# A change to a kernel

A Trainium2 kernel in raw Bass. Each change is traced through the code before it is run; then its result is given, and at the end why.

## The inputs

From the reference program:

~~~python
D_MODEL = 1024
BATCH = 1
SEQ = 256
DEPTH = 1
DEC_BATCH = 8
DEC_SEQ = 8
PAST_LEN = 2048
PAGE_SIZE = 128
N_META = 16
RET_HEADS = 4
RET_DK = D_MODEL // RET_HEADS
RET_DV = 2 * RET_DK
RET_CHUNK = 128
CONV_CH = D_MODEL
CONV_WIDTH = 31
N_EXPERTS = 16
N_GROUPS = 4
EXPERTS_PER_GROUP = N_EXPERTS // N_GROUPS
TOP_K = 2
D_EXPERT = D_MODEL
ROPE_BASE = 10000.0
LN_EPS = 1e-5
N_Q = RET_HEADS * RET_DK
N_K = RET_HEADS * RET_DK
N_V = RET_HEADS * RET_DV
N_G = RET_HEADS * RET_DV
N_GLU = 2 * CONV_CH
N_MERGE = 2 * D_MODEL
N_IN = N_Q + N_K + N_V + N_G + N_GLU + N_MERGE
SPLITS = (N_Q, N_Q + N_K, N_Q + N_K + N_V, N_Q + N_K + N_V + N_G,
          N_Q + N_K + N_V + N_G + CONV_CH, N_Q + N_K + N_V + N_G + N_GLU,
          N_Q + N_K + N_V + N_G + N_GLU + D_MODEL)
kernel_name = "retention_conformer_conv_grouped_moe_deepnorm_step"
_drawn_inputs = setup_inputs
def setup_inputs(seed: int = 0) -> dict:
    key = jax.random.key(seed)
    ks = jax.random.split(key, 24)
    f32 = jnp.float32
    beta = (8.0 * DEPTH) ** -0.25
    nrm = lambda k_, shp: jax.random.normal(k_, shp, dtype=f32)
    col_scale = jnp.ones((N_IN,), f32).at[N_Q + N_K:N_Q + N_K + N_V].set(beta)
    return {
        "x_prompt": nrm(ks[0], (BATCH, SEQ, D_MODEL)),
        "x_sample": nrm(ks[1], (DEC_BATCH, DEC_SEQ, D_MODEL)),
        "state_ret": 0.1 * nrm(ks[2], (DEPTH, DEC_BATCH, RET_HEADS, RET_DK, RET_DV)),
        "state_conv": 0.5 * nrm(ks[3], (DEPTH, DEC_BATCH, CONV_WIDTH - 1, CONV_CH)),
        "meta_tokens": nrm(ks[4], (N_META, D_MODEL)),
        "w_in": nrm(ks[5], (DEPTH, D_MODEL, N_IN)) * (D_MODEL ** -0.5) * col_scale,
        "b_in": 0.02 * nrm(ks[6], (DEPTH, N_IN)),
        "w_ret_o": nrm(ks[7], (DEPTH, N_V, D_MODEL)) * (N_V ** -0.5) * beta,
        "conv_w": nrm(ks[8], (DEPTH, CONV_WIDTH, CONV_CH)) * (CONV_WIDTH ** -0.5),
        "conv_b": 0.02 * nrm(ks[9], (DEPTH, CONV_CH)),
        "conv_ln_g": 1.0 + 0.02 * nrm(ks[10], (DEPTH, CONV_CH)),
        "conv_ln_b": 0.02 * nrm(ks[11], (DEPTH, CONV_CH)),
        "w_conv_o": nrm(ks[12], (DEPTH, CONV_CH, D_MODEL)) * (CONV_CH ** -0.5) * beta,
        "b_conv_o": 0.02 * nrm(ks[13], (DEPTH, D_MODEL)),
        "w_out": nrm(ks[14], (DEPTH, D_MODEL, D_MODEL)) * (D_MODEL ** -0.5) * beta,
        "ln1_g": 1.0 + 0.02 * nrm(ks[15], (DEPTH, D_MODEL)),
        "ln1_b": 0.02 * nrm(ks[16], (DEPTH, D_MODEL)),
        "ln2_g": 1.0 + 0.02 * nrm(ks[17], (DEPTH, D_MODEL)),
        "ln2_b": 0.02 * nrm(ks[18], (DEPTH, D_MODEL)),
        "w_router": nrm(ks[19], (D_MODEL, N_EXPERTS)) * (D_MODEL ** -0.5),
        "b_router": 0.01 * nrm(ks[20], (N_EXPERTS,)),
        "w_gate": nrm(ks[21], (DEPTH, N_EXPERTS, D_MODEL, D_EXPERT)) * (D_MODEL ** -0.5),
        "w_up": nrm(ks[22], (DEPTH, N_EXPERTS, D_MODEL, D_EXPERT)) * (D_MODEL ** -0.5),
        "w_down": nrm(ks[23], (DEPTH, N_EXPERTS, D_EXPERT, D_MODEL)) * (D_EXPERT ** -0.5) * beta,
    }
def setup_inputs(seed=0):
    import zlib
    import numpy as np
    out = dict(_drawn_inputs(seed))
    spreads = {}
    factors = {'conv_ln_g': 4.014,
     'conv_ln_b': 8.0,
     'b_conv_o': 3.886,
     'ln2_g': 8.191,
     'ln2_b': 8.308,
     'b_router': 2.851}
    for name, (base, spread) in spreads.items():
        noise = np.random.default_rng([zlib.crc32(name.encode()), seed]).standard_normal(out[name].shape)
        drawn = base * np.exp(spread * noise) if base else spread * noise
        out[name] = __import__('jax').numpy.asarray(drawn.astype(out[name].dtype))
    for name, factor in factors.items():
        out[name] = (out[name] * factor).astype(out[name].dtype)
    return out
~~~

## The kernel

This version passes the check below. Parts that the changes do not touch are left out, as marked.

~~~python
import numpy as np
import concourse.bass as bass
from concourse import mybir
from contextlib import ExitStack
D = 1024
KT = D // 128
H = 4
DK, DV = 256, 512
NB, NI = 8, 8
NS = NB * NI
NM, SEQ = 16, 256
NP = NM + SEQ
T = NS + NP
TT = 112
NT = T // TT
CW = 31
EL = NB * (CW - 1 + NI)
EXT = EL + CW - 1 + NP
NE, NG, EG = 16, 4, 4
CAP = 96
PAST = 2048
EPS = 1e-5
ALPHA = 2.0 ** 0.25
OFF = dict(q=0, k=D, v=2 * D, g=4 * D, ua=6 * D, ub=7 * D, mr=8 * D, mc=9 * D)
ATT_W = [T - i * TT for i in range(NT)]
ATT_AT = [0, ATT_W[0], ATT_W[0] + ATT_W[1]]
HQ, HKP, HKS, HGAM, HS = 0, NS, NS + NT, NS + NT + NB, NS + NT + NB + 1
TB = {}
# ... lines 29 to 34 left out
TBW = _at
VUB, VUA, VG, VCB, VCW = 0, 2, 4, 8, 10
NV = VCW + 2 * CW
VQK = NV
NVQ = NV + 4
# ... lines 40 to 53 left out
    def put(name, a):
        tab[:a.shape[0], TB[name][0]:TB[name][1]] = a
# ... lines 56 to 76 left out
    def __init__(self, before, names, times=1):
# ... lines 78 to 95 left out
    def uses_after(self):
        return [u + p * self.times for u, p in zip(self.uses0, self.per)]
    def done(self, name, it=0):
        return it * self.n + (self.base + self.at[name] + 1)
    def start(self, it=0):
        return it * self.n + self.base
    def used(self, name, it=0):
        b = self.bank[name]
        return it * self.per[b] + (self.uses0[b] + self.local[name])
    def emptied(self, name, it=0):
        b = self.bank[name]
        return it * self.per[b] + self.uses0[b]
def at_least(eng, sem, value):
    if not isinstance(value, int) or value > 0:
        eng.wait_ge(sem, value)
def alone(eng, waits_met):
    eng.sem_inc(waits_met, 1)
class Units:
    def __init__(self, before, n, times, last, tail):
        self.base = before.base + before.n * before.times if before else 0
        self.n, self.times, self.last, self.tail = n, times, last, tail
    def idx(self, u, it=0):
        return it * self.n + (self.base + u)
def program(nc, x_prompt, x_sample, state_ret, state_conv, meta_tokens, w_in, b_in, w_ret_o, conv_w, conv_b,
# ... lines 120 to 124 left out
    ALU, ACT, AX = mybir.AluOpType, mybir.ActivationFunctionType, mybir.AxisListType
# ... lines 126 to 128 left out
    with ctx:
        base = [(nc.sbuf_base + 31) // 32 * 32]
        high = [0]
        def sb(name, shape, dt=f32):
            size = 4 * int(np.prod(shape[1:]))
            t = nc.alloc_sbuf_tensor_at(name, shape, dt, offset=base[0])
            base[0] += (size + 31) // 32 * 32
            high[0] = max(high[0], base[0])
            return t
        def sem(name):
            return ctx.enter_context(nc.semaphore(name))
# ... lines 140 to 156 left out
        E = sb("E", [128, 2, EXT])
# ... lines 158 to 176 left out
        after = base[0]
# ... lines 178 to 183 left out
        u_tok = sb("u_tok", [NS, 256])
        up_tok = sb("up_tok", [CW - 1, 256])
        stats = sb("stats", [TT, NT, 6])
        mv = sb("mv", [TT, NT, 2])
# ... lines 188 to 208 left out
        MR, MH = 8, 3
        DR = 4
# ... lines 211 to 256 left out
        bank = [ctx.enter_context(nc.psum_tensor(f"bank{i}", [128, 512], f32)) for i in range(8)]
        ident = tab[:, TB["ident"][0]:TB["ident"][1]]
        PRE = Stage(None, [f"Pxt{i}" for i in range(6)] + ["Pvec", "Pbqk", "Pvec2"])
        HEAD = Stage(PRE, ["Fub0", "Fub1", "Fua0", "Fua1", "Phist0", "Phist1", "Fq0", "Fq1", "Fk0", "Fk1",
# ... lines 261 to 264 left out
        GATE = Stage(HEAD, ["Fmc0", "Fmc1", "Fmr0", "Fmr1"])
        MEAN = Stage(GATE, ["Pmean"])
        GATE1 = Stage(MEAN, ["Fmc0", "Fmc1", "Fmr0", "Fmr1"])
        VAR = Stage(GATE1, ["Pvar"])
        GATE2 = Stage(VAR, ["Fmc0", "Fmc1", "Fmr0", "Fmr1"], 2)
        CONV = Stage(GATE2, ["Fc0", "Fc1", "Fc2", "Fc3"], 2)
        WOUT = Stage(CONV, [x for n in range(2) for x in [f"-wp{n}{t}" for t in range(NT)] + [f"Pw{n}{t}" for t in range(NT)]])
        X1T = Stage(WOUT, [x for t in range(NT) for x in (f"Pxt{2 * t}", f"Pxt{2 * t + 1}", f"Plog{t}")] + ["Ppos"])
        MNAMES = [x for j in range(4) for x in (f"Fg{2 * j}", f"Fg{2 * j + 1}", f"Fu{2 * j}", f"Fu{2 * j + 1}")]
        MNAMES += [x for n in range(2) for x in [f"-dp{n}{t}" for t in range(NT)] + [f"Pd{n}{t}" for t in range(NT)]]
        MOE = Stage(X1T, MNAMES, NE)
        def expert_groups(p, following):
            return ([f"-g{p}0a", f"Fg{p}0", f"-u{p}0a", f"Fu{p}0", f"-g{p}1a", f"Fg{p}1", f"Pht{p}0"]
                    + [f"Pxt{p}{j}" for j in range(2)] * following + [f"-u{p}1a", f"Fu{p}1", f"-d{p}0a", f"Pht{p}1", f"-d{p}1a",
                       f"Pd{p}0", f"Pd{p}1"])
        FIRST = Stage(X1T, ["Pxt0", "Pxt1"])
        PAIR = Stage(FIRST, expert_groups(0, 1) + expert_groups(1, 1), NE // 2 - 1)
        LAST = Stage(PAIR, expert_groups(0, 1) + expert_groups(1, 0))
        U_HEAD = Units(None, 10, H, ["ub1", "ua1", "q1", "k1", "vp2", "v2", "g1", "g3", "wr3", "wr7"], [4])
        U_GATE = Units(U_HEAD, 2, 4, ["mc1", "mr1"], [2])
        U_CONV = Units(U_GATE, 2, 2, ["c1", "c3"], [2])
        U_WOUT = Units(U_CONV, 4, 1, ["wp02", "w02", "wp12", "w12"], [2])
        NORMS = 2 * H
        U_MOE = Units(None, 12, NE, [f"{x}{2 * j + 1}" for j in range(4) for x in "gu"] + ["dp02", "d02", "dp12", "d12"], [3, 3])
        def unit_groups(p):
            return [f"g{p}0a", f"g{p}0", f"u{p}0a", f"u{p}0", f"g{p}1a", f"g{p}1", f"u{p}1a", f"u{p}1",
                    f"d{p}0a", f"d{p}1a", f"d{p}0", f"d{p}1"]
        U_PAIR = Units(None, 24, NE // 2, unit_groups(0) + unit_groups(1), None)
        LEAD, MLEAD = 2, MR
# ... lines 294 to 337 left out
        def F_view(t, slot):
            return t[:, slot, :].rearrange("p (k n) -> p k n", k=KT)
        def T_view(t, slot):
            return t[:, slot, :].rearrange("p (k n) -> p k n", k=4)
        def samples(ap):
            return ap[:, 0:EL].rearrange("p (b w) -> p b w", b=NB)
        @block.sync
        def _(sp):
            sp.sem_inc(lo_ready, LEAD)
            sp.sem_inc(mlo_ready, MLEAD)
            for i in range(8):
                sp.sem_inc(evac[i], 1)
            sp.dma_start(tab[:], tables).then_inc(s_tab, 16)
            sp.dma_start(x_in[0:NS, 0, :], x_sample.rearrange("b i d -> (b i) d")).then_inc(s_x, 16)
            sp.dma_start(x_in[NS:NS + NM, 0, :], meta_tokens).then_inc(s_x, 16)
            sp.dma_start(x_in[NS + NM:TT, 0, :], x_prompt[0, 0:TT - NS - NM, :]).then_inc(s_x, 16)
            for t in range(1, NT):
                a = t * TT - NS - NM
                sp.dma_start(x_in[:, t, :], x_prompt[0, a:a + TT, :]).then_inc(s_x, 16)
            def unit(units, u, it, parts, view=F_view):
                c = units.idx(u, it)
                at_least(sp, lo_ready, c - 1 + LEAD)
                alone(sp, waits_met)
                slot = u % 2
                for a, b, src in parts:
                    sp.dma_start(view(raw, slot)[:, :, a:b], src).then_inc(raw_full[slot], 16)
            with sp.Fori(0, H) as h:
                for u, name in enumerate(("ub", "ua", "q", "k")):
                    unit(U_HEAD, u, h, [(0, 256, w_in_v[:, :, ds(h * 256 + OFF[name], 256)])])
                for j in range(2):
                    unit(U_HEAD, 4 + j, h, [(0, DV, w_in_v[:, 4 * j:4 * j + 4, ds(h * DV + OFF["v"], DV)])], T_view)
                for j in range(2):
                    unit(U_HEAD, 6 + j, h, [(0, 256, w_in_v[:, :, ds(h * DV + (OFF["g"] + 256 * j), 256)])])
                for j in range(2):
                    unit(U_HEAD, 8 + j, h, [(0, 512, w_ret_v[:, ds(h * 4, 4), 512 * j:512 * j + 512])], T_view)
            with sp.Fori(0, 4) as j:
                for u, name in enumerate(("mc", "mr")):
                    unit(U_GATE, u, j, [(0, 256, w_in_v[:, :, ds(j * 256 + OFF[name], 256)])])
            with sp.Fori(0, 2) as j:
                for u in range(2):
                    unit(U_CONV, u, j, [(0, 256, w_conv_v[:, :, ds(j * 512 + 256 * u, 256)])])
            for n in range(2):
                for half in range(2):
                    unit(U_WOUT, 2 * n + half, 0, [(0, 512, w_out_v[:, 4 * half:4 * half + 4, 512 * n:512 * n + 512])], T_view)
            def pair_unit(v, it):
                if v >= MR:
                    sp.wait_ge(mlo_ready, U_PAIR.idx(v, it) + (MLEAD + 1 - MR))
                    alone(sp, waits_met)
                more, v = divmod(v, 24)
                p, u = divmod(v, 12)
                w, n, half = ((w_gate, 0, u), (w_up, 0, u - 2), (w_gate, 1, u - 4), (w_up, 1, u - 6))[u // 2] if u < 8 else (w_down, u % 2, (u - 8) // 2)
                e = it * 2 + (2 * more + p)
                src = w[0][ds(e, 1)].rearrange("e (t p) n -> p (e t) n", p=128)
                sp.dma_start(T_view(mraw, v % MR), src[:, 4 * half:4 * half + 4, 512 * n:512 * n + 512]).then_inc(mraw_full[v % MR], 16)
            sp.wait_ge(mlo_done, 2)
            for v in range(MR):
# ... lines 394 to 398 left out
            sp.wait_ge(most_ready, 1)
            with sp.If(sp.value_load(most_i[0:1, 0:1], min_val=0, max_val=T) <= CAP):
                with sp.Fori(0, NE // 2 - 1) as it:
                    for v in range(MR, MR + 24):
                        pair_unit(v, it)
                for v in range(MR, 24):
                    pair_unit(v, NE // 2 - 1)
            with sp.Else():
                for i in range(MR):
                    sp.wait_ge(mraw_full[i], 16)
                with sp.Fori(0, NE) as e:
                    for u in range(12):
                        c = U_MOE.idx(u, e)
# ... lines 412 to 436 left out
        N_ROWS = 12
        @block.gpsimd
        def _(pool):
            def rows(dst, src):
                pool.dma_start(dst, src).then_inc(s_rows, 16)
# ... lines 442 to 444 left out
            rows(vrows[VUA:VUA + 2, :, :], hj(OFF["ua"], 2))
            rows(vrows[VG:VG + 4, :, :], hj(OFF["g"], 4))
            rows(vrows[VCB:VCB + 2, :, :], conv_b[0].rearrange("(h j p) -> j h p", h=H, j=2))
            for j in range(2):
                rows(vrows[VCW + j * CW:VCW + (j + 1) * CW, :, :],
                     conv_w[0].rearrange("w (h j p) -> j w h p", h=H, j=2)[j])
            rows(qkrows[:, :], b_in[0, 0:2 * D].rearrange("(a p) -> a p", p=256))
            for name, src in (("mc", b_v[OFF["mc"] // 128:OFF["mc"] // 128 + 8, :]),
                              ("mr", b_v[OFF["mr"] // 128:OFF["mr"] // 128 + 8, :]),
                              ("lng", conv_ln_g[0].rearrange("(a p) -> a p", p=128)),
                              ("lnb", conv_ln_b[0].rearrange("(a p) -> a p", p=128)),
                              ("bco", b_conv_o[0].rearrange("(a p) -> a p", p=128))):
                rows(v2rows[V2[name]:V2[name] + 8, :], src)
            pool.dma_start(wr_sb[:], w_router.rearrange("(t p) n -> p t n", p=128)).then_inc(s_wrt, 16)
            pool.dma_start(br_bc[:], b_router.rearrange("(a n) -> a n", a=1).to_broadcast([TT, NE])).then_inc(s_wrt, 16)
            pool.wait_ge(group_done, PRE.done("vec2"))
            pool.sem_inc(head_stored, 1)
            with pool.Fori(0, H) as h:
                at_least(pool, group_done, HEAD.start(h))
                alone(pool, waits_met)
                pool.dma_start(hist[:, :, :], state_conv[0].rearrange("(a b) w c -> (b w) a c", a=2)[:, :, ds(h * 256, 256)]
                               ).then_inc(hist_full, 16)
                pool.dma_start(vb[:, :], b_in[0:1, ds(h * DV + OFF["v"], DV)].to_broadcast([TT, DV])).then_inc(vb_full, 16)
                pool.dma_start(dec[:, :], decay[ds(h, 1)].rearrange("h p n -> p (h n)")).then_inc(dec_full, 16)
                for b in range(NB):
                    pool.dma_start(st[:, b, :, :], state_ret[0, b][ds(h, 1)].rearrange("h (p t) n -> p (h t) n", t=2)
                                   ).then_inc(st_full[b], 16)
                pool.wait_ge(evac[HEAD.bank["uS"]], HEAD.used("uS", h) + 1)
                alone(pool, waits_met)
                for b in range(NB):
                    pool.dma_start(new_conv_sample[0, b, CW - 1 - NI:CW - 1, ds(h * 256, 256)],
                                   u_tok[b * NI:(b + 1) * NI, :]).then_inc(u_stored, 16)
                pool.wait_ge(evac[HEAD.bank["uP"]], HEAD.used("uP", h) + 1)
                alone(pool, waits_met)
                pool.dma_start(new_conv_prompt[0, 0, :, ds(h * 256, 256)], up_tok[:, :]).then_inc(u_stored, 16)
# ... lines 480 to 506 left out
            pool.dma_start(ln_bc[:, 1, :], ln1_b.to_broadcast([TT, D])).then_inc(s_ln, 16)
            pool.dma_start(new_conv_sample[0, :, 0:CW - 1 - NI, :], state_conv[0, :, NI:CW - 1, :]).then_inc(moved_up, 16)
            pool.wait_ge(zero_ready, 1)
            for r in range(NE * CAP // 128):
# ... lines 511 to 520 left out
            pool.wait_ge(slots_ready, 2)
            with pool.If(pool.value_load(most_i[0:1, 0:1], min_val=0, max_val=T) <= CAP):
                for k in range(2):
                    for t in range(NT):
# ... lines 525 to 530 left out
                def stored(stage, p, it):
                    n = f"d{p}1"
                    pool.wait_ge(evac[stage.bank[n]], stage.used(n, it) + 1)
                    alone(pool, waits_met)
                with pool.Fori(0, NE // 2 - 1) as it:
                    for p in range(2):
                        stored(PAIR, p, it)
# ... lines 538 to 556 left out
        def _(pe):
            def group(stage, name, it, mms, begin=True, m=128, n=512):
                for out, a, b, s, e in mms:
                    i = pe.matmul(out, a, b, start=s, stop=e)
                i.then_inc(group_done, 1)
            def room(stage, name, it):
                at_least(pe, evac[stage.bank[name]], stage.used(name, it))
            def split_ready(units, u, it):
                pe.wait_ge(lo_ready, units.idx(u, it) + (1 + LEAD))
            def three(out, w_h, w_l, x_h, x_l, first, last):
                return [(out, w_h, x_h, first, False), (out, w_h, x_l, False, False), (out, w_l, x_h, False, last)]
            def f_group(stage, name, it, wh, wl, cols, xh, xl, kts=KT):
                room(stage, name, it)
                out = bank[stage.bank[name]][:, 0:T]
                mms = []
                for k in range(kts):
                    mms += three(out, wh[:, k, cols], wl[:, k, cols], xh[:, k, :], xl[:, k, :], k == 0, k == kts - 1)
                group(stage, name, it, mms)
# ... lines 575 to 588 left out
            def turn(stage, name, it, parts):
                room(stage, name, it)
                alone(pe, waits_met)
                for out, in_, n in parts:
                    i = pe.transpose(out, in_, ident[0:n, 0:n])
                i.then_inc(group_done, 1)
            def gathered_path():
                def tokens(stage, names, q, it, value):
                    pe.wait_ge(xg_full[q], value)
                    for j, name in enumerate(names):
                        b = bank[stage.bank[name]]
                        turn(stage, name, it, [(b[:, i * CAP:(i + 1) * CAP], xg_tok[:, q, (4 * j + i) * 128:(4 * j + i + 1) * 128], CAP) for i in range(4)])
                def half(stage, v, it, wit, name, kh, xh, xl):
                    pe.wait_ge(mlo_ready, U_PAIR.idx(v, wit) + (1 + MLEAD))
                    if kh == 0:
                        room(stage, name, it)
                    out = bank[stage.bank[name]][0:CAP, :]
                    wh, wl = T_view(mhi, v % MH), T_view(mlo, v % MH)
                    mms = []
                    for k in range(4):
                        kk = 4 * kh + k
                        mms += [(out, xh[:, kk, :], wh[:, k, :], kk == 0, False), (out, xh[:, kk, :], wl[:, k, :], False, False),
                                (out, xl[:, kk, :], wh[:, k, :], False, kk == KT - 1)]
                    group(stage, name, it, mms)
                def h_turn(stage, p, j, it):
                    pe.wait_ge(evac[stage.bank[f"u{p}{j}"]], stage.used(f"u{p}{j}", it) + 1)
                    alone(pe, waits_met)
                    b = bank[stage.bank[f"ht{p}{j}"]]
                    turn(stage, f"ht{p}{j}", it, [(b[:, i * CAP:(i + 1) * CAP], h_tok[:, (4 * j + i) * 128:(4 * j + i + 1) * 128], CAP) for i in range(4)])
                def evacuated(stage, name, it):
                    pe.wait_ge(evac[stage.bank[name]], stage.used(name, it) + 1)
# ... lines 620 to 642 left out
                for j in range(2):
                    evacuated(FIRST, f"xt{j}", 0)
                with pe.Fori(0, NE // 2 - 1) as it:
                    for p in range(2):
                        if p == 0:
# ... lines 648 to 652 left out
            def dense_path():
                pe.wait_ge(x1lo_ready, 6)
                with pe.Fori(0, NE) as e:
                    for u in range(12):
                        pe.wait_ge(mlo_ready, U_MOE.idx(u, e) + (1 + MLEAD))
# ... lines 658 to 665 left out
                            t_unit(MOE, half, None, [f"d{n}{t}" for t in range(NT)], e, T_view(mhi, s), T_view(mlo, s), h_hi, h_lo)
            pe.wait_ge(s_tab, 16)
            pe.wait_ge(s_x, 16 * 5)
            for t in range(NT):
                for j in range(2):
                    n = f"xt{2 * t + j}"
                    b = bank[PRE.bank[n]]
                    turn(PRE, n, 0, [(b[:, i * TT:(i + 1) * TT], x_in[:, t, (4 * j + i) * 128:(4 * j + i + 1) * 128], TT) for i in range(4)])
            pe.wait_ge(s_rows, 16 * N_ROWS)
            b = bank[PRE.bank["vec"]]
            turn(PRE, "vec", 0, [(b[:, h * NV:(h + 1) * NV], vrows[:, h, :], NV) for h in range(H)])
            b = bank[PRE.bank["bqk"]]
            turn(PRE, "bqk", 0, [(b[:, 8 * p:8 * p + 8], qkrows[:, p:256:2], 8) for p in range(2)])
            b = bank[PRE.bank["vec2"]]
            turn(PRE, "vec2", 0, [(b[:, 0:40], v2rows[:, :], 40)])
            for n in [f"xt{i}" for i in range(6)]:
                pe.wait_ge(evac[PRE.bank[n]], PRE.used(n) + 1)
            with pe.Fori(0, H) as h:
                for u, name in enumerate(("ub", "ua", "q", "k")):
                    if u == 2:
                        pe.wait_ge(hist_full, h * 16 + 16)
                        for c in range(2):
                            b = bank[HEAD.bank[f"hist{c}"]]
                            turn(HEAD, f"hist{c}", h, [(b[:, a * 120:a * 120 + 120], hist[:, a, c * 128:(c + 1) * 128], 120) for a in range(2)])
                    split_ready(U_HEAD, u, h)
                    wh, wl = F_view(hi, u % 2), F_view(lo, u % 2)
                    for m in range(2):
                        cols = slice(m * 128, (m + 1) * 128) if u < 2 else slice(m, 256, 2)
                        f_group(HEAD, f"{name}{m}", h, wh, wl, cols, xT_hi, xT_lo)
                for c in range(2):
                    pe.wait_ge(evac[HEAD.bank[f"ua{c}"]], HEAD.used(f"ua{c}", h) + 1)
                b = bank[HEAD.bank["uS"]]
                turn(HEAD, "uS", h, [(b[0:NS, c * 128:(c + 1) * 128], us[:, c, :], 128) for c in range(2)])
                b = bank[HEAD.bank["uP"]]
                turn(HEAD, "uP", h, [(b[0:CW - 1, c * 128:(c + 1) * 128], E[:, c, EXT - CW + 1:EXT], 128) for c in range(2)])
                for half in range(2):
                    split_ready(U_HEAD, 4 + half, h)
# ... lines 703 to 708 left out
                def scores(i):
                    name = f"att{i}"
                    room(HEAD, name, h)
                    out = bank[HEAD.bank[name]][0:TT, 0:ATT_W[i]]
                    group(HEAD, name, h, [(out, kr[:, p, i * TT:(i + 1) * TT], qr[:, p, i * TT:T], p == 0, p == 1) for p in range(2)])
# ... lines 714 to 766 left out
                    for m in range(4):
                        f_group(HEAD, f"wr{4 * j + m}", h, T_view(hi, j), T_view(lo, j), slice(m * 128, (m + 1) * 128), sg_hi, sg_lo, 4)
            def gates(stage, first, j):
                for u, name in enumerate(("mc", "mr")):
                    split_ready(U_GATE, u + 2 * first, j)
                    for m in range(2):
                        f_group(stage, f"{name}{m}", j, F_view(hi, u), F_view(lo, u), slice(m * 128, (m + 1) * 128), xT_hi, xT_lo)
            gates(GATE, 0, 0)
            pe.wait_ge(conv_done, 1)
            ones = tab[:, TB["mean"][0]:TB["mean"][1]]
            pe.wait_ge(evac[HEAD.bank["wr7"]], HEAD.used("wr7", H - 1) + 1)
            room(MEAN, "mean", 0)
            group(MEAN, "mean", 0, [(bank[MEAN.bank["mean"]][:, 0:T], ones, cT[:, k, :], k == 0, k == KT - 1) for k in range(KT)])
            gates(GATE1, 1, 0)
            pe.wait_ge(csq_ready, 1)
            room(VAR, "var", 0)
            group(VAR, "var", 0, [(bank[VAR.bank["var"]][:, 0:T], ones, csq[:, k, :], k == 0, k == KT - 1) for k in range(KT)])
            with pe.Fori(0, 2) as j:
                gates(GATE2, 2, j)
            pe.wait_ge(clo_ready, 1)
            with pe.Fori(0, 2) as j:
                for u in range(2):
                    split_ready(U_CONV, u, j)
                    for m in range(2):
                        f_group(CONV, f"c{2 * u + m}", j, F_view(hi, u), F_view(lo, u), slice(m * 128, (m + 1) * 128), c_hi, c_lo)
            for n in range(2):
                for half in range(2):
                    pe.wait_ge(mlo_done, half + 1)
                    split_ready(U_WOUT, 2 * n + half, 0)
                    t_unit(WOUT, half, None, [f"w{n}{t}" for t in range(NT)], 0, T_view(hi, half), T_view(lo, half), m_hi, m_lo)
            def router(t):
                for n in (2 * t, 2 * t + 1):
                    pe.wait_ge(evac[X1T.bank[f"xt{n}"]], X1T.used(f"xt{n}") + 1)
                room(X1T, f"log{t}", 0)
                out = bank[X1T.bank[f"log{t}"]]
                group(X1T, f"log{t}", 0, [(out[0:TT, 0:NE], x1T_f[:, k, t * TT:(t + 1) * TT], wr_sb[:, k, :], k == 0, k == KT - 1) for k in range(KT)])
            pe.wait_ge(s_wrt, 32)
            for t in range(NT):
# ... lines 805 to 819 left out
            pe.wait_ge(most_ready, 1)
            with pe.If(pe.value_load(most_i[0:1, 0:1], min_val=0, max_val=T) <= CAP):
                gathered_path()
            with pe.Else():
                dense_path()
        def split_hi(act, units, stage, u, it, R, RH, src, dst, full, ready, used=0):
            slot, hslot = u % R, u % RH
            act.wait_ge(full[slot], (it * (units.n // R) + ((units.base + u) // R + 1 + used)) * 16)
            if u >= RH:
                act.wait_ge(group_done, stage.done(units.last[u - RH], it))
            else:
                act.wait_ge(group_done, stage.start(it) - sum(units.tail[:RH - 1 - u]))
            act.activation(dst[:, hslot, :], src[:, slot, :], ACT.Copy).then_inc(ready, 1)
        def split_lo(dve, units, u, it, R, RH, src, h, l, hready, lready):
            dve.wait_ge(hready, units.idx(u, it) + 1)
            dve.tensor_tensor(l[:, u % RH, :], src[:, u % R, :], h[:, u % RH, :].bitcast(f32), ALU.subtract).then_inc(lready, 1)
        def took(stage, name, it=0):
            return evac[stage.bank[name]], stage.used(name, it) + 1
        @block.scalar
        def _(act):
            def S(units, stage, u, it):
                split_hi(act, units, stage, u, it, 2, 2, raw, hi, raw_full, hi_ready)
            def SM(u, it):
                split_hi(act, U_MOE, MOE, u, it, DR, MH, mraw, mhi, mraw_full, mhi_ready, 1)
            def full(stage, name, it=0):
                act.wait_ge(group_done, stage.done(name, it))
                return bank[stage.bank[name]], evac[stage.bank[name]]
            for i in range(6):
                b, e = full(PRE, f"xt{i}")
                t, j = divmod(i, 2)
                act.activation(xT_hi[:, 4 * j:4 * j + 4, t * TT:(t + 1) * TT], b[:, 0:4 * TT].rearrange("p (k n) -> p k n", k=4), ACT.Copy).then_inc(s_xhi, 1)
            b, e = full(PRE, "vec")
            act.activation(vec[:, :, 0:NV], b[:, 0:H * NV].rearrange("p (h n) -> p h n", h=H), ACT.Copy).then_inc(e, 1)
            b, e = full(PRE, "bqk")
            for p in range(2):
                i = act.activation(vec[:, :, VQK:VQK + 4].rearrange("p h (q r) -> p r q h", r=2)[:, p],
                                   b[:, 8 * p:8 * p + 8].rearrange("p (q h) -> p q h", q=2), ACT.Copy)
            i.then_inc(e, 1)
            b, e = full(PRE, "vec2")
            act.activation(vec2[:, :], b[:, 0:40], ACT.Copy).then_inc(e, 1)
            act.wait_ge(raw_full[0], 16)
            act.activation(hi[:, 0, :], raw[:, 0, :], ACT.Copy).then_inc(hi_ready, 1)
            with act.Fori(0, H) as h:
                S(U_HEAD, HEAD, 1, h)
                act.wait_ge(hv_ready, h * 2 + 2)
                for c in range(2):
                    b, e = full(HEAD, f"ub{c}", h)
                    act.activation(sub[:, c, :], b[:, 0:T], ACT.Sigmoid, bias=hv[:, VUB + c:VUB + c + 1]).then_inc(e, 1)
                S(U_HEAD, HEAD, 2, h)
                S(U_HEAD, HEAD, 3, h)
                for c in range(2):
                    b, e = full(HEAD, f"hist{c}", h)
                    act.activation(samples(E[:, c, :])[:, :, 0:CW - 1], b[:, 0:240].rearrange("p (b w) -> p b w", b=NB), ACT.Copy).then_inc(e, 1)
                for u in (4, 5):
                    S(U_HEAD, HEAD, u, h)
                act.wait_ge(head_stored, h + 1)
                b, e = full(HEAD, "uS", h)
                act.activation(u_tok[:, :], b[0:NS, 0:256], ACT.Copy).then_inc(e, 1)
                b, e = full(HEAD, "uP", h)
                act.activation(up_tok[:, :], b[0:CW - 1, 0:256], ACT.Copy).then_inc(e, 1)
                S(U_HEAD, HEAD, 6, h)
                S(U_HEAD, HEAD, 7, h)
# ... lines 882 to 909 left out
            def normalised():
                act.wait_ge(rv_ready, NORMS + 1)
                act.activation(rstd_c[:, :], rstd_c[:, :], ACT.Sqrt).then_inc(rstd_done, 1)
                for k in range(KT):
                    act.wait_ge(cn_ready, k + 1)
                    act.activation(cT[:, k, :], cT[:, k, :], ACT.Silu, scale=vec2[:, V2["lng"] + k:V2["lng"] + k + 1],
                                   bias=vec2[:, V2["lnb"] + k:V2["lnb"] + k + 1]).then_inc(csilu_ready, 1)
            def gates(stage, it, j, between=None):
                for u, (name, g) in enumerate((("mc", gc), ("mr", gr))):
                    if u and between:
                        between()
                    for m in range(2):
                        b, e = full(stage, f"{name}{m}", it)
                        k = 2 * j + m
                        act.activation(g[:, k, :], b[:, 0:T], ACT.Sigmoid, bias=vec2[:, V2[name] + k:V2[name] + k + 1]).then_inc(e, 1)
                    slot = u
                    act.wait_ge(raw_full[slot], 16 * ((U_GATE.base + 2 * j + 2 + u) // 2 + 1))
                    act.activation(hi[:, slot, :], raw[:, slot, :], ACT.Copy).then_inc(hi_ready, 1)
# ... lines 928 to 950 left out
            act.wait_ge(most_ready, 1)
            with act.If(act.value_load(most_i[0:1, 0:1], min_val=0, max_val=T) <= CAP):
                def hi_of(v, stage, it, wit):
                    act.wait_ge(mraw_full[v % MR], (wit * (24 // MR) + (v // MR + 1)) * 16)
                    if v >= MH:
                        act.wait_ge(group_done, stage.done(U_PAIR.last[v - MH], it))
                    elif stage is not FIRST:
                        act.wait_ge(group_done, stage.start(it))
                    act.activation(mhi[:, v % MH, :], mraw[:, v % MR, :], ACT.Copy).then_inc(mhi_ready, 1)
                def turned_hi(stage, name, it, dst, ready):
                    b, e = full(stage, name, it)
                    act.activation(dst, b[:, 0:4 * CAP].rearrange("p (k n) -> p k n", k=4), ACT.Copy).then_inc(ready, 1)
                def swish(stage, name, it):
                    b, e = full(stage, name, it)
                    act.activation(sgt[:, :], b[0:CAP, :], ACT.Silu).then_inc(e, 1)
# ... lines 966 to 987 left out
                for j in range(2):
                    turned_hi(FIRST, f"xt{j}", 0, xg_hi[:, 0, 4 * j:4 * j + 4, :], xghi_ready)
                with act.Fori(0, NE // 2 - 1) as it:
                    for p in range(2):
                        expert(PAIR, p, it, it, True)
                expert(LAST, 0, 0, NE // 2 - 1, True)
                expert(LAST, 1, 0, NE // 2 - 1, False)
            with act.Else():
                for i in range(MR):
                    act.wait_ge(mraw_full[i], 16)
                for i in range(6):
                    t, j = divmod(i, 2)
                    act.activation(x1T_hi[:, 4 * j:4 * j + 4, t * TT:(t + 1) * TT], x1T_f[:, 4 * j:4 * j + 4, t * TT:(t + 1) * TT], ACT.Copy).then_inc(x1hi_ready, 1)
                with act.Fori(0, NE) as e_:
                    for u in range(14):
                        if u < 12:
# ... lines 1004 to 1020 left out
        def _(dve):
            step = {"base": 0, "it": 0, "n": 0, "local": 0, "sem": dve_step}
            def count(ins):
                ins.then_inc(step["sem"], 1)
                step["local"] += 1
                return step["it"] * step["n"] + (step["base"] + step["local"])
            def link(ins):
                dve.wait_ge(step["sem"], count(ins))
            def turns(it, n):
                step.update(base=step["base"] + step["local"], it=it, n=n, local=0)
            def turns_end(times):
                assert step["local"] == step["n"], step
                step.update(base=step["base"] + step["n"] * times, it=0, n=0, local=0)
            def L(units, u, it):
                split_lo(dve, units, u, it, 2, 2, raw, hi, lo, hi_ready, lo_ready)
            def LM(u, it):
                split_lo(dve, U_MOE, u, it, DR, MH, mraw, mhi, mlo, mhi_ready, mlo_ready)
            def full(stage, name, it=0):
                dve.wait_ge(group_done, stage.done(name, it))
                return bank[stage.bank[name]], evac[stage.bank[name]]
            dve.memset(zeros[:, :], 0.0).then_inc(zero_ready, 1)
            i = dve.memset(E[:, :, EL:EL + CW - 1], 0.0)
            count(i)
            count(dve.memset(retT[:, :, :], 0.0))
# ... lines 1045 to 1055 left out
            conv_last = [None, None]
            def conv(c, h, w0, w1):
                out = cT[:, ds(h * 2 + c, 1), :].rearrange("p a n -> p (a n)")
                parts = [(out[:, NS:T], lambda w: E[:, c, EL + w:EL + w + NP]),
                         (out[:, 0:NS].rearrange("p (b i) -> p b i", b=NB), lambda w: samples(E[:, c, :])[:, :, w:w + NI])]
                for w in range(w0, w1):
                    tap = hv[:, VCW + c * CW + w:VCW + c * CW + w + 1]
                    for q, (o, src) in enumerate(parts):
                        if w == 0:
                            ins = dve.tensor_scalar(o, src(w), tap, hv[:, VCB + c:VCB + c + 1], ALU.mult, ALU.add)
                        else:
                            dve.wait_ge(dve_step, conv_last[q])
                            ins = dve.scalar_tensor_tensor(o, src(w), tap, o, ALU.mult, ALU.add)
                        conv_last[q] = count(ins)
                if w1 == CW:
                    dve.wait_ge(dve_step, conv_last[1])
            L(U_HEAD, 0, 0)
            with dve.Fori(0, H) as h:
                turns(h, 4 * CW + 2 * NT + 2)
                dve.tensor_copy(hv[:, :], vec[:, ds(h, 1), :].rearrange("p a n -> p (a n)")).then_inc(hv_ready, 1)
                dve.tensor_copy(hs[:, :], tab[:, ds(h * HS + TB["heads"][0], HS)]).then_inc(hv_ready, 1)
                dve.wait_ge(hv_ready, h * 2 + 2)
                for u in (1, 2):
                    L(U_HEAD, u, h)
                for c in range(2):
                    b, e = full(HEAD, f"ua{c}", h)
                    dve.wait_ge(*took(HEAD, f"ub{c}", h))
                    bias = hv[:, VUA + c:VUA + c + 1]
                    dve.scalar_tensor_tensor(samples(E[:, c, :])[:, :, CW - 1:CW - 1 + NI], b[:, 0:NS].rearrange("p (b i) -> p b i", b=NB),
                                             bias, sub[:, c, 0:NS].rearrange("p (b i) -> p b i", b=NB), ALU.add, ALU.mult)
                    dve.scalar_tensor_tensor(us[:, c, :], b[:, 0:NS], bias, sub[:, c, 0:NS], ALU.add, ALU.mult)
                    dve.scalar_tensor_tensor(E[:, c, EL + CW - 1:EXT], b[:, NS:T], bias, sub[:, c, NS:T], ALU.add, ALU.mult).then_inc(e, 1)
                L(U_HEAD, 3, h)
                cos, sin = tab[:, TB["cos"][0]:TB["cos"][1]], tab[:, TB["sin"][0]:TB["sin"][1]]
                for n, (name, r) in enumerate((("q", qr), ("k", kr))):
                    for m, (f0, f1) in enumerate(((cos, sin), (sin, cos))):
# ... lines 1092 to 1125 left out
                def decayed(t):
                    b, e = full(HEAD, f"att{t}", h)
                    a = slice(ATT_AT[t], ATT_AT[t] + ATT_W[t])
                    dve.tensor_tensor(att[:, a], b[0:TT, 0:ATT_W[t]], dec[:, a], ALU.mult).then_inc(e, 1)
# ... lines 1130 to 1134 left out
                decayed(2)
                conv(0, h, 23, CW)
                L(U_HEAD, 8, h)
                conv(1, h, 0, 15)
# ... lines 1139 to 1155 left out
                        dve.scalar_tensor_tensor(st[:, s, p, :], st[:, s, p, :], hs[:, HGAM:HGAM + 1], b[:, :], ALU.mult, ALU.add).then_inc(e, 1)
                for m in range(4):
                    dve.wait_ge(*took(HEAD, f"g{m}", h))
                for t in range(NT):
                    cols = slice(t * TT, (t + 1) * TT)
                    b, e = full(HEAD, f"oT{t}", h)
                    dve.tensor_tensor(sg_f[:, :, :], b[:, 0:4 * TT].rearrange("p (j n) -> p j n", j=4), rt[:, :, cols], ALU.mult).then_inc(e, 1)
                    dve.wait_ge(sghi_ready, h * NT + (t + 1))
                    dve.tensor_tensor(sg_lo[:, :, cols], sg_f[:, :, :], sg_hi[:, :, cols].bitcast(f32), ALU.subtract).then_inc(sglo_ready, 1)
                    dve.wait_ge(sglo_ready, h * NT + (t + 1))
                for m in range(8):
                    b, e = full(HEAD, f"wr{m}", h)
                    dve.tensor_tensor(retT[:, m, :], b[:, 0:T], retT[:, m, :], ALU.add).then_inc(e, 1)
                    conv(1, h, 15 + 2 * m, min(17 + 2 * m, CW))
                    if m == 4:
                        L(U_HEAD, 10, h)
                dve.wait_ge(*took(HEAD, "wr7", h))
                turns_end(H)
            dve.sem_inc(conv_done, 1)
            for v in range(1, 4):
                L(U_GATE, v, 0)
            b, e = full(MEAN, "mean")
            for k in range(KT):
                dve.tensor_tensor(cT[:, k, :], cT[:, k, :], b[:, 0:T], ALU.subtract).then_inc(csub_ready, 1)
            dve.wait_ge(csub_ready, KT)
            dve.sem_inc(e, 1)
            for v in range(4, 6):
                L(U_GATE, v, 0)
            b, e = full(VAR, "var")
            dve.tensor_scalar(rstd_c[:, :], b[:, 0:T], EPS, None, ALU.add).then_inc(e, 1)
            dve.wait_ge(*took(VAR, "var"))
            dve.reciprocal(rstd_c[:, :], rstd_c[:, :]).then_inc(rv_ready, 1)
            L(U_GATE, 6, 0)
            dve.wait_ge(rstd_done, NORMS + 1)
            for k in range(KT):
# ... lines 1191 to 1243 left out
            def wide(x):
                return x.unsqueeze(2).to_broadcast([TT, NT, NE])
# ... lines 1246 to 1254 left out
            P = gt[:, 1, :, :]
# ... lines 1256 to 1289 left out
            steps_before = dict(step)
            with dve.If(most_now <= CAP):
                def lo_of(v, wit):
                    dve.wait_ge(mhi_ready, U_PAIR.idx(v, wit) + 1)
                    dve.tensor_tensor(mlo[:, v % MH, :], mraw[:, v % MR, :], mhi[:, v % MH, :].bitcast(f32), ALU.subtract).then_inc(mlo_ready, 1)
                def turned_lo(stage, name, it, lo_, hi_, ready, value):
                    b, e = full(stage, name, it)
                    dve.wait_ge(ready, value)
                    dve.tensor_tensor(lo_, b[:, 0:4 * CAP].rearrange("p (k n) -> p k n", k=4), hi_.bitcast(f32), ALU.subtract).then_inc(e, 1)
                def hidden(stage, p, n, it):
                    b, e = full(stage, f"u{p}{n}", it)
                    dve.wait_ge(*took(stage, f"g{p}{n}", it))
                    dve.tensor_tensor(h_tok[:, 512 * n:512 * n + 512], b[0:CAP, :], sgt[:, :], ALU.mult).then_inc(e, 1)
# ... lines 1303 to 1330 left out
                dve.sem_inc(turned, 1)
                with dve.Fori(0, NE // 2 - 1) as it:
                    for p in range(2):
                        expert(PAIR, p, it, it, True)
# ... lines 1335 to 1339 left out
                for t in range(NT):
                    dve.wait_ge(gathered[t], 32)
                    for k in range(2):
                        g = gs[:, 3 + 2 * k, t:t + 1]
                        link(dve.scalar_tensor_tensor(y[:, t, :], y_back[:, 2 * t + k, :], g, y[:, t, :], ALU.mult, ALU.add))
            with dve.Else():
                steps_gathered, local_gathered = dict(step), step["local"]
                step.update(steps_before)
# ... lines 1348 to 1350 left out
                for i in range(6):
# ... lines 1352 to 1354 left out
                    dve.tensor_tensor(x1T_lo[a], x1T_f[a], x1T_hi[a].bitcast(f32), ALU.subtract).then_inc(x1lo_ready, 1)
                with dve.Fori(0, NE) as e_:
                    turns(e_, 1)
                    at_least(dve, evac[MOE.bank["d12"]], MOE.emptied("d12", e_))
                    link(dve.tensor_copy(g_e[:, :], gates[:, :, ds(e_, 1)].rearrange("p t a -> p (t a)")))
                    for u in range(14):
# ... lines 1361 to 1376 left out
                        elif v in (9, 11):
                            n = (v - 8) // 2
                            for t in range(NT):
# ... lines 1380 to 1382 left out
                                dve.scalar_tensor_tensor(o, b[0:TT, :], g_e[:, t:t + 1], o, ALU.mult, ALU.add).then_inc(e, 1)
                    turns_end(NE)
                for n in range(2):
                    for t in range(NT):
# ... lines 1387 to 1392 left out
_INS = ["x_prompt", "x_sample", "state_ret", "state_conv", "meta_tokens", "w_in", "b_in", "w_ret_o", "conv_w", "conv_b",
        "conv_ln_g", "conv_ln_b", "w_conv_o", "b_conv_o", "w_out", "ln1_g", "ln1_b", "ln2_g", "ln2_b", "w_router",
        "b_router", "w_gate", "w_up", "w_down", "tables", "decay"]
_OUTS = [((1, SEQ, D), "float32"), ((NB, NI, D), "float32"), ((1, 1, H, DK, DV), "float32"), ((1, 1, CW - 1, D), "float32"),
         ((1, NB, H, DK, DV), "float32"), ((1, NB, CW - 1, D), "float32")]
def kernel(**inputs):
    import numpy as _np
    import concourse.bacc as _bacc
    from concourse import mybir as _mybir
    from concourse.bass_utils import run_bass_kernel_spmd as _run
    nc = _bacc.Bacc("TRN2", target_bir_lowering=False, num_devices=1)
    inputs = {**inputs, **constants()}
    arrays, args = {}, []
    for name in _INS:
        a = _np.ascontiguousarray(inputs[name])
        arrays[f"in_{name}_dram"] = a
        args.append(nc.dram_tensor(f"in_{name}_dram", a.shape, _mybir.dt.from_np(a.dtype), kind="ExternalInput").ap())
    for i, (shape, dtype) in enumerate(_OUTS):
        args.append(nc.dram_tensor(f"out_{i}_dram", shape, _mybir.dt.from_np(_np.dtype(dtype)), kind="ExternalOutput").ap())
    for name in ("x_slots", "y_slots"):
        args.append(nc.dram_tensor(name, (NE * CAP, D), _mybir.dt.float32, kind="Internal").ap())
# ... lines 1414 to 1417 left out
~~~

## The check

Each version is built for the chip and then run in the instruction-level simulator with its race detector on. The run must end, and the outputs must be finite and agree with the reference within bounds. A version can fail by a data race, a semaphore race, a deadlock, NaN or inf, wrong values, a read of memory that it has not written, or a refusal by the build. The simulator fills memory that was never written with NaN and refuses most reads of bytes that still belong to an earlier tile.

## Change 1, to the kernel above

~~~diff
--- before.py
+++ after.py
@@ -361,7 +361,7 @@
                 slot = u % 2
                 for a, b, src in parts:
                     sp.dma_start(view(raw, slot)[:, :, a:b], src).then_inc(raw_full[slot], 16)
-            with sp.Fori(0, H) as h:
+            for h in range(H):
                 for u, name in enumerate(("ub", "ua", "q", "k")):
                     unit(U_HEAD, u, h, [(0, 256, w_in_v[:, :, ds(h * 256 + OFF[name], 256)])])
                 for j in range(2):
@@ -370,10 +370,10 @@
                     unit(U_HEAD, 6 + j, h, [(0, 256, w_in_v[:, :, ds(h * DV + (OFF["g"] + 256 * j), 256)])])
                 for j in range(2):
                     unit(U_HEAD, 8 + j, h, [(0, 512, w_ret_v[:, ds(h * 4, 4), 512 * j:512 * j + 512])], T_view)
-            with sp.Fori(0, 4) as j:
+            for j in range(4):
                 for u, name in enumerate(("mc", "mr")):
                     unit(U_GATE, u, j, [(0, 256, w_in_v[:, :, ds(j * 256 + OFF[name], 256)])])
-            with sp.Fori(0, 2) as j:
+            for j in range(2):
                 for u in range(2):
                     unit(U_CONV, u, j, [(0, 256, w_conv_v[:, :, ds(j * 512 + 256 * u, 256)])])
             for n in range(2):
@@ -459,7 +459,7 @@
             pool.dma_start(br_bc[:], b_router.rearrange("(a n) -> a n", a=1).to_broadcast([TT, NE])).then_inc(s_wrt, 16)
             pool.wait_ge(group_done, PRE.done("vec2"))
             pool.sem_inc(head_stored, 1)
-            with pool.Fori(0, H) as h:
+            for h in range(H):
                 at_least(pool, group_done, HEAD.start(h))
                 alone(pool, waits_met)
                 pool.dma_start(hist[:, :, :], state_conv[0].rearrange("(a b) w c -> (b w) a c", a=2)[:, :, ds(h * 256, 256)]
@@ -680,7 +680,7 @@
             turn(PRE, "vec2", 0, [(b[:, 0:40], v2rows[:, :], 40)])
             for n in [f"xt{i}" for i in range(6)]:
                 pe.wait_ge(evac[PRE.bank[n]], PRE.used(n) + 1)
-            with pe.Fori(0, H) as h:
+            for h in range(H):
                 for u, name in enumerate(("ub", "ua", "q", "k")):
                     if u == 2:
                         pe.wait_ge(hist_full, h * 16 + 16)
@@ -781,10 +781,10 @@
             pe.wait_ge(csq_ready, 1)
             room(VAR, "var", 0)
             group(VAR, "var", 0, [(bank[VAR.bank["var"]][:, 0:T], ones, csq[:, k, :], k == 0, k == KT - 1) for k in range(KT)])
-            with pe.Fori(0, 2) as j:
+            for j in range(2):
                 gates(GATE2, 2, j)
             pe.wait_ge(clo_ready, 1)
-            with pe.Fori(0, 2) as j:
+            for j in range(2):
                 for u in range(2):
                     split_ready(U_CONV, u, j)
                     for m in range(2):
@@ -859,7 +859,7 @@
             act.activation(vec2[:, :], b[:, 0:40], ACT.Copy).then_inc(e, 1)
             act.wait_ge(raw_full[0], 16)
             act.activation(hi[:, 0, :], raw[:, 0, :], ACT.Copy).then_inc(hi_ready, 1)
-            with act.Fori(0, H) as h:
+            for h in range(H):
                 S(U_HEAD, HEAD, 1, h)
                 act.wait_ge(hv_ready, h * 2 + 2)
                 for c in range(2):
@@ -1070,8 +1070,7 @@
                 if w1 == CW:
                     dve.wait_ge(dve_step, conv_last[1])
             L(U_HEAD, 0, 0)
-            with dve.Fori(0, H) as h:
-                turns(h, 4 * CW + 2 * NT + 2)
+            for h in range(H):
                 dve.tensor_copy(hv[:, :], vec[:, ds(h, 1), :].rearrange("p a n -> p (a n)")).then_inc(hv_ready, 1)
                 dve.tensor_copy(hs[:, :], tab[:, ds(h * HS + TB["heads"][0], HS)]).then_inc(hv_ready, 1)
                 dve.wait_ge(hv_ready, h * 2 + 2)
@@ -1170,7 +1169,6 @@
                     if m == 4:
                         L(U_HEAD, 10, h)
                 dve.wait_ge(*took(HEAD, "wr7", h))
-                turns_end(H)
             dve.sem_inc(conv_done, 1)
             for v in range(1, 4):
                 L(U_GATE, v, 0)
~~~

### Trace

1. The hunks in order.
- sync: three `Fori` loops become Python loops. They touch `raw`, `lo_ready`, `waits_met`, `raw_full`, and the slices of `w_in_v`, `w_ret_v` and `w_conv_v`.
- gpsimd: the head loop. It touches `hist`, `vb`, `dec`, `st`, the stores of `u_tok` and `up_tok`, and `group_done` and `evac` waits.
- tensor: the head loop, the GATE2 loop and the CONV loop. They touch the PSUM banks, `group_done`, `evac` and `lo_ready`.
- scalar: the head loop. It touches `hi`, `sub`, `E`, `u_tok`, `up_tok` and `hi_ready`.
- vector: the head loop, with `turns(h, 4 * CW + 2 * NT + 2)` and `turns_end(H)` removed. It touches `dve_step` values, `hv`, `hs`, `cT`, `E` and `st`.

2. Sync, U_HEAD. `idx(u, it)` is `it * 10 + u`, since base is 0. At h=0, u=0, c=0, so the wait is `lo_ready >= 1`, and `sp.sem_inc(lo_ready, LEAD)` has already given 2. At h=0, u=2 it is 3, met by the first split. At h=2, u=0 it is 21, and at h=3, u=9 it is 40. The same formula served the register form. Each trip has one part per unit, so `raw_full[u % 2]` gains 80 per trip, as before.

3. Does any slice leave its tensor when h is a plain integer? At h=3 the q slice starts at 768 and ends at 1024. The v slice starts at 3·512+2048=3584 and ends at 4096, which is where g begins. `ds(h * 4, 4)` gives 12 to 16, the last four of the sixteen row tiles of N_V=2048. The shape from `ds` keeps its width, so the `T_view` destination of 4 × 512 still matches. `ds` on a plain integer already occurs: `pair_unit` is called with `NE // 2 - 1`, and its `ds(e, 1)` then receives a Python number. That closes the slice form.

4. Sync, U_GATE and U_CONV. U_GATE.base is 10·4=40. Trip j=0, u=0 waits for 41, j=2 for 45, j=3, u=1 for 48. U_CONV.base is 48: j=0, u=0 waits for 49, j=1, u=1 for 52. U_WOUT begins at 52, independent of how the loops are emitted. The scalar and vector consumers compute the same absolute numbers.

5. Could `at_least` now drop a wait that the register form kept? It skips only an integer that is zero or less, and a wait for such a value would hold nothing back. For gpsimd, `HEAD.start(h)` is `h * n + base`, with base the nine PRE groups, so it is at least 9 and stays. For `room`, the value is the stage's prior use count, and the initial `sp.sem_inc(evac[i], 1)` is unaffected. The constructor is partly left out, but all its results are Python arithmetic in `it`, linear, so integer and register trips agree. No protection is lost.

6. Gpsimd body. Trip h=0 loads `hist` after `group_done` reaches the start of HEAD; trip h=3 waits for 3n+9. The stores wait on `evac` for `uS` and `uP`, each preceded by `wait_ge` and `alone`, with the same values. Nothing depended on a branch: the DMA ordering comes from semaphores, and the Trainium skill says that only a full completion increment orders DMAs. The middle of the body is left out; the diff does not alter it.

7. Names captured by closures. `scores(i)` in tensor and `decayed(t)` in vector read h from the enclosing function. Each is redefined in each Python trip, so a call within that trip sees the current h. Does a body rebind h? `turn(PRE, "vec", ...)` uses h in a comprehension, which has its own scope in Python 3, and it precedes the loop. The printed inner loops use u, name, m, c, b, t, j and half. In the sync U_GATE and U_CONV loops and the tensor loops, j is not rebound inside. `split_lo` names a parameter `h`, but locally.

8. Tensor GATE2. `gates(GATE2, 2, j)` asks for `split_ready(U_GATE, u + 4, j)`: 40+2j+4+u+3. For j=0, u=0 that is 47, for j=1, u=1 it is 50. U_GATE has eight units, 40 to 47, and the last finished value is 47+3=50. CONV: j=0, u=0 needs 48+3=51, and j=1, u=1 needs 54. These agree with what sync loads.

9. Vector counter. Initially `it`, `n` and `base` are 0. `count` returns `it * n + base + local`. Let the prologue leave local=P. Formerly `turns` set base=P, n=4·31+6+2=132, local=0, so instruction i of trip h got P+132h+i. Now local runs on from P, and trip h has produced 132h before it, so instruction i gets P+132h+i. First: P+1. Trip 2: P+264+i. Last: P+528. The removed assertion guaranteed 132 counted instructions per trip, and the counted lines are unchanged.

10. After the loop, formerly base=P+528, local=0; now base=0, local=P+528. The sum is equal, and `it` and `n` are 0 both ways. A later `turns` sets base to base plus local, so `turns(e_, 1)` starts equally. `steps_before = dict(step)` copies the whole state and the Else branch restores it. `local_gathered = step["local"]` is now larger by P+528. The printed lines show no use of it that goes wrong, and no verdict is drawn from it.

11. `conv_last`. Formerly it held expressions in h; now integers. At w=0 no wait is emitted and `conv_last[q]` is replaced, so no tap waits on a stale entry of the previous trip. The chunk `conv(0, h, 23, CW)` continues from the earlier chunk of the same c. The channel 1 chunks are 0–15, then 15+2m to 17+2m; m=7 gives 29 to 31, which reaches CW and emits the final wait. The read-after-write chain on `cT` therefore keeps its waits, which the Trainium skill calls often required on the same engine.

12. Did the back edge order anything else? The next trip overwrites `hv`. Scalar's reads of it as the `ub` bias complete before `took(HEAD, "ub...")`. Vector's own conv reads of it are all counted before the final `conv_last[1]` wait, and the tail waits on `took(HEAD, "wr7", h)`. `hs` feeds the `st` update, well before those waits in Vector's strict FIFO. `hv_ready` at h=3 is waited for at 8, after both copies. The next `E` writes wait on `group_done` for `ua`, which tensor issues later in trip h+1, and the conv reads of `E` are finished by the final wait.

13. Scalar. `u_tok` is rewritten after `head_stored >= h + 1`, which starts at 1 from gpsimd: 1, then 4 at the last trip. Splits use `stage.start(it)` and `stage.done`, equal in value. The end of the body is left out but unaltered.

14. Nothing printed changes an operand's engine, memory or shape, and no SBUF or PSUM is added. The riskiest change is the `dve_step` numbering once `turns` is gone; the closing line is `return step["it"] * step["n"] + (step["base"] + step["local"])`, which yields P+132h+i either way. The remaining doubt is whether the left-out lines use `local_gathered`. The forecast is a pass.

Verdict before the run: it passes the check (chance of passing: 90 in 100).

### Result

The version passed the check. It also gave the right result on a Trainium2 chip.

## Why change 1 passed

A near version deadlocked:

~~~text
DeadlockException: Deadlock detected!
simulate(): machine quiescent with 19 timeline(s) still parked — deadlock:
  core 0 I-214: parked on SemWait { wait: SyncWait { sync_type: semaphore, id: 112, ant_name: Some("lo_ready"), wait_mode: sem_ge_imm, wait_value: Some(19), wait_reg: None }, receive_overhead_ns: 0 }
  core 0 I-2279: parked on SemWait { wait: SyncWait { sync_type: semaphore, id: 106, ant_name: Some("evac5"), wait_mode: sem_ge_imm, wait_value: Some(14), wait_reg: None }, receive_overhead_ns: 12 }
[cut]
~~~

From that version to this one:

~~~diff
--- before.py
+++ after.py
@@ -1072,5 +1072,4 @@
             L(U_HEAD, 0, 0)
             for h in range(H):
-                turns(h, 4 * CW + 2 * NT + 2)
                 dve.tensor_copy(hv[:, :], vec[:, ds(h, 1), :].rearrange("p a n -> p (a n)")).then_inc(hv_ready, 1)
                 dve.tensor_copy(hs[:, :], tab[:, ds(h * HS + TB["heads"][0], HS)]).then_inc(hv_ready, 1)
@@ -1171,5 +1170,4 @@
                         L(U_HEAD, 10, h)
                 dve.wait_ge(*took(HEAD, "wr7", h))
-                turns_end(H)
             dve.sem_inc(conv_done, 1)
             for v in range(1, 4):
~~~

The most fragile place is the numbering of `dve_step`. `turns` starts with `base=step["base"] + step["local"]` and also stores `it`, and `count` returns `it * n + (base + local)`. Under `Fori` the body is traced once, so the base is P and trip h gives P + 132h + i.

The near version calls `turns` in every Python trip. At h=1 the base is already P + 528, since `turns_end(H)` ran at the end of trip 0, and `it * n` adds another 132, so instruction i waits for P + 660 + i while the semaphore reaches only P + 132 + i. The taps wait on `conv_last[q]`, so Vector stops in trip 1.

The message fits. A `lo_ready` wait of 19 is unit 16 for tensor's `split_ready` (h=1, u=6) or unit 18 for sync (h=1, u=8), and Vector makes those increments. The text does not name the engine, and Vector's own parked wait is cut, so that link is likely.

With both calls gone, `local` simply runs on. `it` and `n` stay 0, and the same `count` line gives P + 132h + i, exactly the number of increments made. `turns_end(H)` had to go too: in the near version it stood in the loop body, and each call adds `n * times` = 528 to the base where one trip makes only 132 increments; with `turns` gone, `n` stays 0 and its assertion `step["local"] == step["n"]` would fail. The rule comes from the code.

The trace in hindsight. Step 9 decided it, and step 10 carried the count past the loop. Step 12 says "The next `E` writes wait on `group_done` for `ua`". Scalar's `hist` copies also write `E` in trip h+1. They are kept behind the old conv reads by `act.wait_ge(hv_ready, h * 2 + 2)`, because Vector makes those increments after its final `conv_last[1]` wait. Step 7's list, "use u, name, m, c, b, t, j and half", omits `n`, `r`, `f0`, `f1`, `p` and others; none rebinds h. The other recounted numbers hold. Steps 5, 6, 10 and 13 touched left-out lines. The pass settles the doubt over `local_gathered` and the unseen bodies for the checked run.

To carry over. When a register loop becomes a Python loop, check every build-time counter that the body updates: a helper that advances its base on each call and also adds `it * n` counts the earlier trips twice.
